# A change to a kernel

A Trainium2 kernel in raw Bass. Each change is traced through the code before it is run; then its result is given, and at the end why.

## The inputs

From the reference program:

~~~python
D_MODEL = 1024
BATCH = 1
SEQ = 256
DEPTH = 1
RET_WIDTH = D_MODEL
RET_HEADS = 8
RET_HEAD_DIM = RET_WIDTH // RET_HEADS
RET_CHUNK = 128
ROPE_BASE = 10000.0
LRU_WIDTH = D_MODEL
LRU_BLOCKS = 8
LRU_BLOCK_DIM = LRU_WIDTH // LRU_BLOCKS
LRU_C = 8.0
CONV_WIDTH = 4
MIX_WIDTH = RET_WIDTH + LRU_WIDTH
IN_SPLITS = (RET_WIDTH, 2 * RET_WIDTH, 3 * RET_WIDTH, 4 * RET_WIDTH, 4 * RET_WIDTH + LRU_WIDTH)
IN_WIDTH = 4 * RET_WIDTH + 2 * LRU_WIDTH
NORM_EPS = 1e-6
D_MIX = D_MODEL
HEAD_DIM = 64
ATTN_WIDTH = D_MIX // 2
CONV_WIDTH_2 = D_MIX // 4
POOL_WIDTH = D_MIX - ATTN_WIDTH - CONV_WIDTH_2
N_ATTN_HEADS = ATTN_WIDTH // HEAD_DIM
POOL_WINDOWS = (2, 4, 8, 16)
N_POOL_GROUPS = len(POOL_WINDOWS)
POOL_GROUP = POOL_WIDTH // N_POOL_GROUPS
CONV_K = 3
MOBA_BLOCK = 256
MOBA_TOP_K = 3
NUM_BUCKETS = 32
MAX_DISTANCE = 1024
D_FF = ((8 * D_MODEL // 3 + 255) // 256) * 256
IN_COLS = 3 * ATTN_WIDTH + 3 * CONV_WIDTH_2 + POOL_WIDTH
DEEPNORM_ALPHA = (2.0 * DEPTH) ** 0.25
def setup_inputs(seed=0):
    out = dict(first_inputs(seed))
    for name, value in second_inputs(seed + 1).items():
        if name != "x":
            out[name + "_2"] = value
    for name, value in third_inputs(seed + 2).items():
        if name != "x":
            out[name + "_3"] = value
    return out
def setup_inputs(seed=0):
    import zlib
    import numpy as np
    out = dict(_drawn_inputs(seed))
    spreads = {}
    factors = {'conv_b': 3.721,
     'gate_a_b': 8.0,
     'gate_x_b': 8.0,
     'mem_norm_3': 8.0,
     'ffn1_norm_3': 5.315,
     'xattn_norm_3': 8.0,
     'ffn2_norm_3': 5.523,
     'rwkv_w1_3': 8.0,
     'rwkv_w2_3': 8.0,
     'rwkv_a0_3': 6.872,
     'rwkv_k_k_3': 8.0,
     'rwkv_k_a_3': 5.341,
     'rwkv_ln_w_3': 6.423,
     'rwkv_ln_b_3': 8.0,
     'gmlp_v_norm_3': 33.467,
     'gmlp_b_s_3': 5.336}
    for name, (base, spread) in spreads.items():
        noise = np.random.default_rng([zlib.crc32(name.encode()), seed]).standard_normal(out[name].shape)
        drawn = base * np.exp(spread * noise) if base else spread * noise
        out[name] = __import__('jax').numpy.asarray(drawn.astype(out[name].dtype))
    for name, factor in factors.items():
        out[name] = (out[name] * factor).astype(out[name].dtype)
    return out
~~~

## The kernel

This version passes the check below. Parts that the changes do not touch are left out, as marked.

~~~python
import math
from contextlib import ExitStack
import numpy as np
import concourse.bass as bass
from concourse import mybir
F32 = mybir.dt.float32
ALU = mybir.AluOpType
ACT = mybir.ActivationFunctionType
AX = mybir.AxisListType
P = 128
T = 256
C = 1024
KB = C // P
UNITS = 6
UNIT = 2048
BANKS = 4
FF = 2816
FFI = FF // 256
# ... lines 19 to 33 stand in the diff
        unit, bank = unit + np_ + nd, bank + np_
    out["end"] = (unit, bank)
    return out
PLAN = plan()
# ... lines 38 to 126 left out
    def step(self, ins):
        self.n += 1
        ins.then_inc(self.sem, 1)
        self.eng.wait_ge(self.sem, self.n)
# ... lines 131 to 133 left out
        self.S = Sems(nc, ctx)
        def sb(name, shape):
            return ctx.enter_context(nc.sbuf_tensor("sb_" + name, shape, F32))
        self.ring = sb("ring", [P, UNITS, UNIT])
# ... lines 138 to 140 left out
        self.xn = sb("xn", [P, KB, T])
        self.sq = sb("sq", [P, KB, T])
        self.rstd = sb("rstd", [P, 512])
        self.std = sb("std", [P, 512])
        self.eps = sb("eps", [P, 4])
        self.th = sb("th", [P, 2, 512])
        self.t1 = sb("t1", [P, 2, 512])
        self.hid = sb("hid", [P, 2, 512])
        self.work = [sb(f"work{i}", [P, KB, T]) for i in range(NWORK)]
        self.small = sb("small", [P, 256])
        self.xg = self.work[6]
        self.gates = self.work[9][:, :, :].rearrange("p a b -> p (a b)")\
            .rearrange("p (g n o) -> p g n o", g=2, n=8)
        self.pad = sb("pad", [P, KB, T + 4])
        self.relb = sb("relb", [P, 8])
        self.relg = sb("relg", [8, 384])
        self.table = sb("table", [P, 8, 384])
        self.wpool = sb("wpool", [P, 2, P])
        self.ps = ctx.enter_context(nc.psum_tensor("ps", [P, 8, 512], F32))
# ... lines 160 to 164 left out
    def wait_loaded(self, eng, n, j=None):
        v = 16 * (n // UNITS + 1)
        eng.wait_ge(self.S[f"unit_loaded{n % UNITS}"], v if j is None else j * 16 + v)
    def wait_done(self, eng, n, j=None):
        v = n // UNITS + 1
        eng.wait_ge(self.S[f"unit_done{n % UNITS}"], v if j is None else j + v)
    def wait_read(self, eng, q, j=None):
        v = q // BANKS + 1
        eng.wait_ge(self.S[f"bank_read{q % BANKS}"], v if j is None else j + v)
    def bank(self, q):
        return self.ps[:, q % BANKS, :]
    def read(self, ins, q):
        ins.then_inc(self.S[f"bank_read{q % BANKS}"], 1)
# ... lines 178 to 204 left out
def norm_units(c, pe, name, k):
    n0, q0 = PLAN[name]
    first_unit(c, pe, n0, q0, c.xg, c.S["xg_ready"], 8 * GAINED.index(k))
    rms_tensor(c, pe, NK[k])
    p_unit(c, pe, n0 + 1, q0 + 1, c.xg)
    pe.wait_ge(c.S["xn_ready"], 8 * NK[k] + 8)
def d_unit(c, pe, n, x2, first, last, j=None):
    c.wait_loaded(pe, n, j)
    w = c.ring[:, n % UNITS, :].rearrange("p (k n) -> p k n", k=2)
    for m in range(KB):
        for k in range(2):
            mm = c.nc.tensor.matmul(c.ps[:, 4 + m // 2, (m % 2) * T:(m % 2) * T + T],
                                    w[:, k, m * P:m * P + P], x2(k),
                                    start=first and k == 0 and m % 2 == 0, stop=last and k == 1,
                                    skip_group_check=True)
        if last and m in (1, 3, 5):
            mm.then_inc(c.S["bank_complete"], 1)
    mm.then_inc(c.S[f"unit_done{n % UNITS}"], 1)
def rms_scalar(c, act, k, r):
    for b in range(4):
        act.wait_ge(c.S["h_ready"], 4 * r + b + 1)
        squares(c, k, b, c.h)
    rms_root(c, act, k)
# ... lines 228 to 238 left out
        mm = c.nc.tensor.matmul(c.ps[:, 4, 0:T], c.c("mean_c"), c.sq[:, b, :], start=b == 0, stop=b == KB - 1)
    mm.then_inc(c.S["mean_sq_ready"], 1)
def gain_blocks(c, b, gain, src):
    for m in (2 * b, 2 * b + 1):
        c.nc.vector.tensor_scalar(c.xg[:, m, :], src[:, m, :], c.p(*gain(m)), None, ALU.mult)\
            .then_inc(c.S["xg_ready"], 1)
# ... lines 245 to 254 left out
def rms_vector_gain(c, dve, k, gain, out, src):
    rms_recip(c, dve, k)
    for b in range(KB):
        c.nc.vector.scalar_tensor_tensor(out=out[:, b, :], in0=src[:, b, :], scalar=c.p(*gain(b)),
                                         in1=c.rstd[:, 0:T], op0=ALU.mult, op1=ALU.mult)\
            .then_inc(c.S["xn_ready"], 1)
def rescaled(c, dve, name, u, out):
    n0, q0 = PLAN[name]
    c.wait_done(dve, n0 + u)
    rstd = c.rstd[:, 0:T].rearrange("p (a t) -> p a t", a=1).to_broadcast([P, 2, T])
    c.read(c.nc.vector.tensor_tensor(out, c.bank(q0 + u).rearrange("p (m t) -> p m t", m=2), rstd, ALU.mult),
           q0 + u)
def wait_bank(c, dve, name, n, b):
    if b < 3:
        dve.wait_ge(c.S["bank_complete"], 3 * DPROJ.index(name) + b + 1)
    else:
        c.wait_done(dve, n)
def add_residual(c, dve, name, n, scale, gain=None):
    r = RESID.index(name)
    for b in range(4):
        wait_bank(c, dve, name, n, b)
        c.nc.vector.scalar_tensor_tensor(
            out=c.h[:, 2 * b:2 * b + 2, :], in0=c.ps[:, 4 + b, :].rearrange("p (m t) -> p m t", m=2),
            scalar=scale, in1=c.h[:, 2 * b:2 * b + 2, :], op0=ALU.mult, op1=ALU.add)\
            .then_inc(c.S["h_ready"], 1)
        dve.wait_ge(c.S["h_ready"], 4 * r + b + 1)
        if gain:
            gain_blocks(c, b, gain, c.h)
def gu_unit(n0, i):
    if i < 2:
        return n0 + 2 * i
    return n0 + 5 + 6 * ((i - 2) // 2) + 3 * (i % 2)
def d_unit_of(n0, i):
    if i == 0:
        return n0 + 4
# ... lines 290 to 296 stand in the diff
        p_unit(c, pe, n, q0 + 2 * i, x, j)
        p_unit(c, pe, n + 1, q0 + 2 * i + 1, x, j)
    def d(i, j=None):
# ... lines 300 to 309 stand in the diff
        gu(2, j)
        d(1, j)
        gu(3, j)
        d(2, j)
    gu(FFI - 1)
    d(FFI - 2)
    d(FFI - 1)
def ffn_loop(eng, body):
    body(0, None)
    body(1, None)
    with eng.Fori(0, (FFI - 3) // 2) as j:
# ... lines 321 to 372 stand in the diff
GAINED = [n for n in NORMS if n not in ("mem", "final")]
RESID = ["b1_out", "l0_ffn1", "rw_out", "l0_xo", "l0_ffn2",
         "l1_ffn1", "gm_out", "l1_xo", "l1_ffn2"]
HR = {name: 4 * i + 4 for i, name in enumerate(RESID)}
DPROJ = ["b1_out", "b2_out", "b2_ffn"] + RESID[1:]
def b1_scalar(c, act):
    S, nc, W = c.S, c.nc, c.work
# ... lines 380 to 383 left out
    n0, q0 = PLAN["b1_xlru"]
# ... lines 385 to 390 left out
    nc.scalar.activation(c.small[:, 8:16], c.small[:, 0:8], ACT.Exp, scale=-1.0).then_inc(S["b1_exp"], 1)
# ... lines 392 to 396 left out
        bank = c.ps[:, 6 + n % 2, :]
# ... lines 398 to 405 left out
    n0, q0 = PLAN["b1_q"]
# ... lines 407 to 413 left out
    n0, q0 = PLAN["b1_v"]
# ... lines 415 to 422 left out
    def gate(u):
# ... lines 424 to 430 left out
    for p in range(5):
# ... lines 432 to 439 left out
        if p < 4:
            act.wait_ge(S["b1_o"], p + 1)
            nc.scalar.activation(c.t1[:, 0, :], c.ps[:, 6, :], ACT.Copy).then_inc(S["b1_o_read"], 1)
# ... lines 443 to 446 left out
def b1_tensor(c, pe):
    S, nc, W = c.S, c.nc, c.work
# ... lines 449 to 451 left out
        n0, q0 = PLAN["b1_xlru"]
        p_unit(c, pe, n0 + u, q0 + u, c.xn)
    n0, q0 = PLAN["b1_q"]
    pe.wait_ge(S["con_loaded"], 16)
    def rotate(u):
# ... lines 457 to 459 left out
        nc.tensor.matmul(c.ps[:, 4 + u % 2, :], c.c("rot"), c.hid[:, u % 2, :], start=True, stop=True)\
# ... lines 461 to 467 stand in the diff
        for g in range(2):
            mm = nc.tensor.matmul(c.ps[:, 6 + n % 2, g * T:g * T + T], c.gates[:, g, n, :], W[5][:, n, :],
# ... lines 470 to 477 left out
    n0, q1 = PLAN["b1_v"]
# ... lines 479 to 525 left out
    n0, _ = PLAN["b1_out"]
    pe.wait_ge(S["b1_cen"], 4)
    pe.wait_ge(S["b1_var_read"], 4)
    for u in range(8):
        pe.wait_ge(S["b1_y"] if u < 4 else S["b1_y_lru"], u % 4 + 1)
        src = W[0] if u < 4 else W[7]
        d_unit(c, pe, n0 + u, lambda k: src[:, 2 * (u % 4) + k, :], u == 0, u == 7)
def b1_vector(c, dve, ch):
    S, nc, W = c.S, c.nc, c.work
# ... lines 535 to 560 left out
    ch.step(v.scalar_tensor_tensor(out=s[:, 40:48], in0=s[:, 40:48], scalar=2.0, in1=s[:, 16:24],
                                   op0=ALU.mult, op1=ALU.add))
# ... lines 563 to 568 left out
    def conv(b):
        _, q0 = PLAN["b1_xlru"]
# ... lines 571 to 580 left out
    def rotate(u):
        _, q0 = PLAN["b1_q"]
# ... lines 583 to 589 left out
        v.tensor_tensor(dst, dst, c.t1[:, u % 2, :], ALU.add).then_inc(S["b1_rotated"], 1)
    def decay(n):
        tmp = c.sq if n % 2 == 0 else W[8]
        e1, th, tf, e2 = (tmp[:, 2 + k, :] for k in range(4))
        dve.wait_ge(S["b1_gate_i"], n + 1)
        v.scalar_tensor_tensor(out=W[5][:, n, :], in0=tmp[:, 1, :], scalar=1.0, in1=W[5][:, n, :],
                               op0=ALU.add, op1=ALU.mult).then_inc(S["b1_ix"], 1)
        dve.wait_ge(S["b1_gate_ready"], 4 * n + 4)
        ch.step(v.scalar_tensor_tensor(out=W[6][:, n, :], in0=e1, scalar=1.0, in1=th,
                                       op0=ALU.add, op1=ALU.mult))
        ch.step(v.tensor_scalar(W[6][:, n, :], W[6][:, n, :], 1.0, None, ALU.add))
        v.scalar_tensor_tensor(out=W[7][:, n, :], in0=e2, scalar=1.0, in1=tf,
                               op0=ALU.add, op1=ALU.mult).then_inc(S["b1_gate_used"], 1)
# ... lines 603 to 610 left out
            decay(u - 5)
    for n in range(3, 8):
# ... lines 613 to 619 stand in the diff
        dve.wait_ge(S["b1_gate_tanh"], u + 1)
        c.read(v.scalar_tensor_tensor(out=dst, in0=c.th[:, u % 2, :], scalar=1.0, in1=c.bank(qg + u),
                                      op0=ALU.add, op1=ALU.mult), qg + u)
# ... lines 623 to 628 left out
        ch.step(v.scalar_tensor_tensor(out=W[0][sl], in0=W[0][sl], scalar=0.5, in1=W[9][sl],
                                       op0=ALU.mult, op1=ALU.mult))
# ... lines 631 to 672 left out
def at(v, step, j):
    return v if j is None else j * step + v
def ln_tensor(c, pe, k):
    S, mm = c.S, c.nc.tensor.matmul
# ... lines 677 to 679 left out
        ins = mm(c.ps[:, 4, 0:T], c.c("mean_c"), c.h[:, b, :], start=b == 0, stop=b == KB - 1)
# ... lines 681 to 684 left out
        ins = mm(c.ps[:, 5, 0:T], c.c("mean_c"), c.sq[:, b, :], start=b == 0, stop=b == KB - 1)
# ... lines 686 to 689 left out
    S = c.S
# ... lines 691 to 695 left out
    n0, q0 = PLAN[("mem_k", "mem_v")[k]]
# ... lines 697 to 701 left out
def ln_vector(c, dve, k, n, gain, bias, ch):
    S, v = c.S, c.nc.vector
# ... lines 704 to 716 left out
    for b in range(KB):
        dve.wait_ge(S["ln_sq"], k + 1)
        ch.step(v.scalar_tensor_tensor(out=c.h[:, b, :], in0=c.h[:, b, :], scalar=c.p(gain, b),
                                       in1=c.rstd[:, 0:T], op0=ALU.mult, op1=ALU.mult))
        v.tensor_scalar(c.h[:, b, :], c.h[:, b, :], c.p(bias, b), None, ALU.add).then_inc(S["ln_out"], 1)
# ... lines 722 to 735 left out
    return V
B2_UNITS = {1: "b2_pin", 2: "b2_cc", 4: "b2_cx", 6: "b2_cb"}
# ... lines 738 to 744 stand in the diff
    for name in ("b2_k", "b2_v"):
        n0, q0 = PLAN[name]
# ... lines 747 to 749 left out
            rms_tensor(c, pe, NK["mem"])
    pe.wait_ge(S["std_ready"], NK["mem"] + 1)
    _, qq = PLAN["b2_q"]
    pe.wait_ge(S["b2_bias_read"], 1)
    for s in range(11):
# ... lines 755 to 776 left out
        if s >= 3:
# ... lines 778 to 787 left out
            mm(c.ps[e:e + 64, 7, col:col + T], V.v[:, 0, 64 * hd:64 * hd + 64], pt[:, 0:T],
# ... lines 789 to 795 stand in the diff
    ins.then_inc(S["b2_pool_mm"], 1)
    n0, _ = PLAN["b2_out"]
# ... lines 798 to 803 left out
    pe.wait_ge(S["ln_out"], 8)
    ffn_tensor(c, pe, "b2_ffn", c.h)
    ln_tensor(c, pe, 1)
def mem_unit(c, pe, u):
    n0, q0 = PLAN["mem_k" if u < 4 else "mem_v"]
    if u == 0:
        pe.wait_ge(c.S["xn_ready"], 8 * NK["mem"] + 8)
# ... lines 811 to 817 stand in the diff
    for u in range(2, 6):
        if u == 4:
            rms_root(c, act, NK["mem"])
        c.wait_done(act, n0 + u)
        if u < 4:
            dst = (V.q if u < 2 else V.k)[:, 2 * (u % 2):2 * (u % 2) + 2, :]
            src = c.bank(q0 + u).rearrange("p (m t) -> p m t", m=2)
        else:
            dst = V.v[:, :, (u - 4) * 256:(u - 4) * 256 + 256]
            src = c.bank(q0 + u).rearrange("p (m n) -> p m n", m=2)
# ... lines 828 to 853 left out
    n0, q0 = PLAN["b2_ffn"]
    def body(i, j):
        for g in range(2):
            q = q0 + 2 * i + g
            c.wait_done(act, gu_unit(n0, i) + g, j)
            if i >= 2 and g == 0:
                c.wait_read(act, q0 + 2 * (i - 2) + 1, j)
            for m in range(2):
                blk = 2 * i + m + (22 if g == 0 else 0)
                col = lambda name, k: c.par[:, at(PCOL[name] + k, 4, j):at(PCOL[name] + k, 4, j) + 1] \
                    if j is None else c.par[:, bass.ds(at(PCOL[name] + k, 4, j), 1)]
                nc.scalar.activation(V.cv[2 * g + i % 2][:, m, :],
                                     c.bank(q)[:, m * T:m * T + T], ACT.Identity,
                                     scale=col("ffn_conv_w_2", 88 + blk), bias=col("ffn_conv_b_2", blk))\
                    .then_inc(S["b2_tap0"], 1)
        c.wait_read(act, q0 + 2 * i, j)
        nc.scalar.activation(c.th[:, i % 2, :], V.cv[i % 2].rearrange("p m t -> p (m t)"),
                             ACT.Tanh, scale=0.5).then_inc(S["b2_tanh"], 1)
    ffn_loop(act, body)
    ln_scalar(c, act, 1)
def b2_vector(c, dve, ch):
    S, nc, V = c.S, c.nc, b2_views(c)
# ... lines 876 to 879 left out
    v.tensor_tensor(c.relg[0:8, :], c.ps[0:8, 5, 0:384], c.c("future")[0:8, :], ALU.add)\
        .then_inc(S["b2_bias_read"], 1)
# ... lines 882 to 888 stand in the diff
        if i == 0:
            c.wait_read(dve, PLAN["b2_pin"][1])
        ch.step(v.tensor_copy(V.sums[i][:, :, 0:sh], src[:, :, 0:sh]))
        ch.step(v.tensor_tensor(V.sums[i][:, :, sh:T], src[:, :, sh:T], src[:, :, 0:T - sh], ALU.add))
    def pool_mixer():
# ... lines 894 to 898 left out
        v.tensor_tensor(V.pooled, V.pooled, V.pin, ALU.subtract).then_inc(S["b2_pooled"], 1)
# ... lines 900 to 951 left out
        ins = v.tensor_scalar(V.mix[:, 6 + b, :], c.ps[:, 5, b * T:b * T + T], c.p("pool_scale_2", b), None,
                              ALU.mult)
        ch.step(ins) if b == 0 else ins.then_inc(S["b2_pool"], 1)
    ln_vector(c, dve, 0, PLAN["b2_out"][0] + 3, "ln1_g_2", "ln1_b_2", ch)
    n0, q0 = PLAN["b2_ffn"]
    def body(i, j):
        for g in range(2):
            q = q0 + 2 * i + g
            for tap in (1, 2):
                for m in range(2):
                    blk = 2 * i + m + (22 if g == 0 else 0)
                    k = PCOL["ffn_conv_w_2"] + 44 * (2 - tap) + blk
                    w = c.par[:, k:k + 1] if j is None else c.par[:, bass.ds(at(k, 4, j), 1)]
                    cv = V.cv[2 * g + i % 2][:, m, tap:T]
                    if tap == 1:
                        dve.wait_ge(S["b2_tap0"], at(4 * i + 2 * g + 2, 8, j))
                    else:
                        dve.wait_ge(S["b2_tap"], at(7 * i + (4 if g else 0) + m + 1, 14, j))
                    ins = v.scalar_tensor_tensor(out=cv, in0=c.bank(q)[:, m * T:m * T + T - tap], scalar=w,
                                                 in1=cv, op0=ALU.mult, op1=ALU.add)
                    if g == 0 and tap == 2 and m == 1:
                        c.read(ins, q)
                    else:
                        ins.then_inc(S["b2_tap"], 1)
        dve.wait_ge(S["b2_tanh"], at(i + 1, 2, j))
        c.wait_read(dve, q0 + 2 * i, j)
        v.scalar_tensor_tensor(out=c.t1[:, i % 2, :], in0=c.th[:, i % 2, :], scalar=1.0,
                               in1=V.cv[i % 2].rearrange("p m t -> p (m t)"), op0=ALU.add, op1=ALU.mult)\
            .then_inc(S["b2_half"], 1)
        if i >= 2:
            c.wait_done(dve, d_unit_of(n0, i - 2), j)
        dve.wait_ge(S["b2_tap"], at(7 * i + 7, 14, j))
        dve.wait_ge(S["b2_half"], at(i + 1, 2, j))
        c.read(v.scalar_tensor_tensor(out=c.hid[:, i % 2, :], in0=c.t1[:, i % 2, :], scalar=0.5,
                                      in1=V.cv[2 + i % 2].rearrange("p m t -> p (m t)"),
                                      op0=ALU.mult, op1=ALU.mult), q0 + 2 * i + 1)
    dve.wait_ge(S["b2_o_read"], 4)
    ffn_loop(dve, body)
    ln_vector(c, dve, 1, PLAN["b2_ffn"][0] + 3 * FFI - 1, "ln2_g_2", "ln2_b_2", ch)
# ... lines 991 to 1007 stand in the diff
    norm_units(c, pe, f"l{i}_xq", f"l{i}_x")
    n0, q0 = PLAN[f"l{i}_xq"]
    for u in range(2, 4):
        p_unit(c, pe, n0 + u, q0 + u, c.xn)
    if i == 0:
        for u in range(4):
            c.wait_read(pe, PLAN["mem_k"][1] + u)
            c.wait_read(pe, PLAN["mem_v"][1] + u)
# ... lines 1016 to 1046 left out
    n0, _ = PLAN[f"l{i}_xo"]
# ... lines 1048 to 1050 left out
def xattn_scalar(c, act, i, r):
    S, nc, W = c.S, c.nc, c.work
    rms_scalar(c, act, NK[f"l{i}_x"], r)
    n0, q0 = PLAN[f"l{i}_xq"]
# ... lines 1055 to 1058 left out
    for s in range(7):
        if s < 4:
            act.wait_ge(S["x_max"], 4 * i + s + 1)
            for n in range(2):
                nc.scalar.activation(W[2][:, 2 * s + n, :], c.bank(q0 + s)[:, n * T:n * T + T], ACT.Exp,
                                     scale=1.0 / 16, bias=c.small[:, 4 * s + n:4 * s + n + 1],
# ... lines 1065 to 1080 left out
def xattn_vector(c, dve, i, ch, gain):
    S, W, v, m = c.S, c.work, c.nc.vector, c.small
# ... lines 1083 to 1085 left out
    _, q0 = PLAN[f"l{i}_xq"]
# ... lines 1087 to 1104 left out
    S, W, mm = c.S, c.work, c.nc.tensor.matmul
    norm_units(c, pe, "gm_u", "l1_mix")
    n1, _ = PLAN["gm_u"]
    for u in range(2, 8):
        p_unit(c, pe, n1 + u, PLAN["gm_u"][1] + u, c.xn)
    n0, q1 = PLAN["gm_v"]
# ... lines 1111 to 1124 left out
    n0, _ = PLAN["gm_out"]
# ... lines 1126 to 1130 left out
    S, nc, W = c.S, c.nc, c.work
# ... lines 1132 to 1142 left out
    n0, q0 = PLAN["gm_v"]
    for u in range(8):
        c.wait_done(act, n0 + u)
        bank = c.bank(q0 + u).rearrange("p (m n) -> p m n", m=2)
# ... lines 1147 to 1157 left out
    S, W, v, m = c.S, c.work, c.nc.vector, c.small
# ... lines 1159 to 1241 left out
        k = 12 + 12 * 4 + {"z": g, "q": 4 + g}[kind]
    return RW_VEC * n + k + 1
# ... lines 1244 to 1249 stand in the diff
        for u in range(4):
            if u == 0:
# ... lines 1252 to 1282 left out
    _, qv = PLAN["rw_v"]
# ... lines 1284 to 1286 left out
    for src, ready in ((W[2], ("rw_z_read", 24)), (W[4], ("rw_tilde", 2)), (W[1], ("rw_pool", 1))):
# ... lines 1288 to 1304 left out
    for n in range(2):
# ... lines 1306 to 1312 left out
        for g in range(4):
            for r in range(4):
                _, e, b = rw_head(4 * g + r)
# ... lines 1316 to 1442 left out
        ins = mm(c.ps[:, b // 2, (b % 2) * T:(b % 2) * T + T], c.c("mean_h"), W[7][:, b, :],
                 start=True, stop=True)
# ... lines 1445 to 1449 left out
        ins = mm(c.ps[:, 4 + b // 2, (b % 2) * T:(b % 2) * T + T], c.c("mean_h"), W[6][:, b, :],
                 start=True, stop=True)
        if b % 2:
            ins.then_inc(S["rw_var"], 1)
    n0, _ = PLAN["rw_out"]
# ... lines 1455 to 1459 left out
    S, nc, W, V = c.S, c.nc, c.work, rw_views(c)
# ... lines 1461 to 1463 left out
        n0, q0 = PLAN[name]
# ... lines 1465 to 1530 left out
def rw_vector(c, dve, ch, gain):
    S, W, V, v = c.S, c.work, rw_views(c), c.nc.vector
# ... lines 1533 to 1539 left out
        v.tensor_tensor(c.xn[:, b, :], c.xg[:, b, :], c.rstd[:, 0:T], ALU.mult).then_inc(S["xn_ready"], 1)
# ... lines 1541 to 1547 left out
    _, qk = PLAN["rw_k"]
# ... lines 1549 to 1564 left out
    _, qr = PLAN["rw_r"]
# ... lines 1566 to 1570 left out
        ins = v.tensor_tensor(W[3][:, b, :], c.xn[:, b, :], W[3][:, b, :], ALU.subtract)
# ... lines 1572 to 1576 left out
        ch.step(v.scalar_tensor_tensor(out=W[1][:, b, :], in0=W[6][:, b, :], scalar=1.0,
                                       in1=W[1][:, b, :], op0=ALU.add, op1=ALU.mult))
# ... lines 1579 to 1588 left out
    _, qv = PLAN["rw_v"]
# ... lines 1590 to 1597 left out
    def bank(g):
        return c.ps[:, g, :].rearrange("p (r t) -> p r t", r=4)
# ... lines 1600 to 1602 left out
    for n in range(2):
# ... lines 1604 to 1641 left out
        for cc in range(2):
            ci = 2 * n + cc
            if ci < 3:
                dve.wait_ge(S["rw_s"], ci + 1)
                end = V.pend[:, :, ci:ci + 1].to_broadcast([P, 8, 64])
                ch.step(v.tensor_tensor(V.state, V.state, c.ps[:, 6, :].rearrange("p (b i) -> p b i", b=8),
                                        ALU.add))
                v.tensor_tensor(V.state, V.state, end, ALU.mult).then_inc(S["rw_state"], 1)
# ... lines 1650 to 1663 left out
    for g in range(4):
# ... lines 1665 to 1670 left out
        v.tensor_tensor(W[7][sl], W[5][sl], V.bonus[sl], ALU.add).then_inc(S["rw_out"], 1)
    add_residual(c, dve, "rw_out", PLAN["rw_out"][0] + 3, 1.0, gain)
def b3_scalar(c, act):
    for b in range(4):
# ... lines 1675 to 1681 stand in the diff
    ffn3(c, "l1_ffn1", 2)[0](act, RESID.index("l0_ffn2"))
    gmlp_scalar(c, act, RESID.index("l1_ffn1"))
    xattn_scalar(c, act, 1, RESID.index("gm_out"))
    ffn3(c, "l1_ffn2", 3)[0](act, RESID.index("l1_xo"))
# ... lines 1686 to 1692 stand in the diff
    ffn3(c, "l1_ffn1", 2)[1](pe)
    gmlp_tensor(c, pe)
    xattn_tensor(c, pe, 1)
    ffn3(c, "l1_ffn2", 3)[1](pe)
    rms_tensor(c, pe, NK["final"])
# ... lines 1698 to 1704 stand in the diff
    ffn3(c, "l0_ffn1", 0)[2](dve, ch, gain_of("mix_norm_3", 0))
    rw_vector(c, dve, ch, gain_of("xattn_norm_3", 0))
# ... lines 1707 to 1716 left out
def build(nc, x, params, consts, late_consts, stream, decay, gates, rel_bias, w_pool, bias_rows, mem, lora1,
          lora_wa, lora_g, spatial, spatial_b, out):
    with ExitStack() as ctx:
        c = Ctx(nc, ctx, None)
        S = c.S
        block = ctx.enter_context(nc.Block())
        @block.sync
        def _(sp):
            sp.dma_start(c.h[:, :, :], x).then_inc(S["x_loaded"], 16)
            sp.dma_start(c.par[:, :], params).then_inc(S["par_loaded"], 16)
            for s in range(UNITS):
                sp.dma_start(c.ring[:, s, :], stream[s]).then_inc(S[f"unit_loaded{s}"], 16)
            with sp.Fori(1, N_UNITS // UNITS) as r:
                for s in range(UNITS):
                    unit = sp.snap(r * UNITS + s)
                    sp.wait_ge(S[f"unit_done{s}"], r)
                    sp.dma_start(c.ring[:, s, :], stream[bass.ds(unit, 1)].rearrange("a p n -> (a p) n"))\
                        .then_inc(S[f"unit_loaded{s}"], 16)
            for i in range(2):
                sp.wait_ge(S["xn_ready"], 8 * len(NORMS) - 4 + 4 * i)
                sp.dma_start(out[:, 4 * i:4 * i + 4, :], c.h[:, 4 * i:4 * i + 4, :]).then_inc(S["out_stored"], 16)
            sp.wait_ge(S["out_stored"], 32)
        @block.scalar
        def _(act):
# ... lines 1741 to 1747 stand in the diff
            b3_scalar(c, act)
        @block.tensor
        def _(pe):
# ... lines 1751 to 1754 left out
        def _(dve):
            ch = Chain(dve, S["vector_step"])
            b1_vector(c, dve, ch)
            b2_vector(c, dve, ch)
            b3_vector(c, dve, ch)
# ... lines 1760 to 1773 stand in the diff
            pool.dma_start(c.table[:, :, 0:P], skewed(flat, 127 + P, P)).then_inc(S["bias_loaded"], 16)
# ... lines 1775 to 1780 stand in the diff
            pool.dma_start(V.lora_wa, lora_wa).then_inc(S["lora_loaded"], 16)
# ... lines 1782 to 1786 left out
            nc.gpsimd.tensor_tensor(W[1][:, :, :], W[1][:, :, :], V.grow, ALU.mult).then_inc(S["rw_pool"], 1)
# ... lines 1788 to 1813 stand in the diff
    a = {k: np.asarray(v) for k, v in inputs.items()}
    w1 = a["w_in"]
    cut = [w1[:, i * C:(i + 1) * C] for i in range(6)]
    units = []
    for i in (4, 0, 1, 2, 3, 5):
        units += p_units(cut[i])
    units += d_units(a["w_out"])
    w2 = a["w_in_2"][0]
# ... lines 1822 to 1837 stand in the diff
    cols = []
    for name, width in PARAMS:
# ... lines 1840 to 1870 left out
~~~

## The check

Each version is built for the chip and then run in the instruction-level simulator with its race detector on. The run must end, and the outputs must be finite and agree with the reference within bounds. A version can fail by a data race, a semaphore race, a deadlock, NaN or inf, wrong values, a read of memory that it has not written, or a refusal by the build. The simulator fills memory that was never written with NaN and refuses most reads of bytes that still belong to an earlier tile.

## Change 1, to the kernel above

~~~diff
--- before.py
+++ after.py
@@ -19,15 +19,16 @@
 EPS = 1e-6
 def plan():
     ffn = ("ffn", 2 * FFI, FFI)
+    fast = ("fast", 2, 3 * FFI - 2)
     stages = [("b1_xlru", 4, 0), ("b1_q", 4, 0), ("b1_k", 4, 0), ("b1_v", 4, 0), ("b1_gret", 4, 0),
               ("b1_glru", 4, 0), ("b1_out", 0, 8),
               ("b2_q", 2, 0), ("b2_k", 2, 0), ("b2_v", 2, 0), ("b2_pin", 1, 0), ("b2_cc", 1, 0),
               ("b2_cx", 1, 0), ("b2_cb", 1, 0), ("b2_out", 0, 4), ("mem_k", 4, 0),
-              ("b2_ffn",) + ffn[1:], ("mem_v", 4, 0), ("l0_ffn1",) + ffn[1:],
+              ("b2_ffn",) + ffn[1:], ("mem_v", 4, 0), ("l0_ffn1",) + fast[1:],
               ("rw_r", 4, 0), ("rw_k", 4, 0), ("rw_v", 4, 0), ("rw_out", 0, 4),
-              ("l0_xq", 4, 0), ("l0_xo", 0, 4), ("l0_ffn2",) + ffn[1:],
-              ("l1_ffn1",) + ffn[1:], ("gm_u", 8, 0), ("gm_v", 8, 0), ("gm_out", 0, 8),
-              ("l1_xq", 4, 0), ("l1_xo", 0, 4), ("l1_ffn2",) + ffn[1:]]
+              ("l0_xq", 4, 0), ("l0_xo", 0, 4), ("l0_ffn2",) + fast[1:],
+              ("l1_ffn1",) + fast[1:], ("gm_u", 8, 0), ("gm_v", 8, 0), ("gm_out", 0, 8),
+              ("l1_xq", 4, 0), ("l1_xo", 0, 4), ("l1_ffn2",) + fast[1:]]
     unit, bank, out = 0, 0, {}
     for name, np_, nd in stages:
         out[name] = (unit, bank)
@@ -290,7 +291,7 @@
     if i == FFI - 1:
         return n0 + 3 * FFI - 1
     return n0 + 7 + 6 * ((i - 1) // 2) + 3 * ((i - 1) % 2)
-def ffn_tensor(c, pe, name, x, norm=None):
+def ffn_tensor(c, pe, name, x):
     n0, q0 = PLAN[name]
     def gu(i, j=None):
         n = gu_unit(n0, i)
@@ -300,10 +301,7 @@
         c.wait_read(pe, q0 + 2 * i + 1, j)
         x = c.hid[:, i % 2, :].rearrange("p (m t) -> p m t", m=2)
         d_unit(c, pe, d_unit_of(n0, i), lambda k: x[:, k, :], i == 0, i == FFI - 1, j)
-    if norm:
-        norm_units(c, pe, name, norm)
-    else:
-        gu(0)
+    gu(0)
     gu(1)
     d(0)
     with pe.Fori(0, (FFI - 3) // 2) as j:
@@ -321,52 +319,200 @@
         body(2, j)
         body(3, j)
     body(FFI - 1, None)
-def swiglu_scalar(c, act, name, f):
+FAST = ["l0_ffn1", "l0_ffn2", "l1_ffn1", "l1_ffn2"]
+FAST_UNITS = 3 * FFI - 2
+FAST_OUTS = 2 * (FFI - 1) + 4
+PREPS = 3
+def spread_count(f, i=-1):
+    return 4 * ((FFI + 1) * f + i + 1)
+def prep_tile(c, z):
+    if z % PREPS < 2:
+        flat = c.table[:, :, :].rearrange("p a b -> p (a b)")[:, 1536 * (z % PREPS):1536 * (z % PREPS) + 1536]
+    else:
+        flat = c.pad[:, :, :].rearrange("p a b -> p (a b)")[:, 0:1536]
+    return flat.rearrange("p (s k n) -> p s k n", s=3, k=4)
+def quarters(c, n):
+    w = c.ring[:, n % UNITS, :].rearrange("p (k j i n) -> p k j i n", k=4, j=2, i=2)
+    return [[w[:, :, j, i, :] for j in range(2)] for i in range(2)]
+def prepare_weights(c, pool, f):
+    S, v = c.S, c.nc.gpsimd
+    n0, _ = PLAN[FAST[f]]
+    for u in range(FAST_UNITS):
+        n, z = n0 + 2 + u, FAST_UNITS * f + u
+        a, s = quarters(c, n), prep_tile(c, z)
+        c.wait_loaded(pool, n)
+        if z >= PREPS:
+            back = FAST_UNITS * ((z - PREPS) // FAST_UNITS)
+            c.wait_done(pool, PLAN[FAST[(z - PREPS) // FAST_UNITS]][0] + 2 + z - PREPS - back)
+        v.tensor_tensor(s[:, 0], a[1][0], a[1][1], ALU.add).then_inc(S["fw_ready"], 1)
+        pool.wait_ge(S["fw_ready"], 4 * z + 1)
+        v.tensor_tensor(s[:, 1], s[:, 0], a[0][0], ALU.subtract).then_inc(S["fw_ready"], 1)
+        v.tensor_tensor(a[1][0], a[0][0], a[1][0], ALU.subtract).then_inc(S["fw_ready"], 1)
+        pool.wait_ge(S["fw_ready"], 4 * z + 2)
+        v.tensor_tensor(s[:, 2], a[0][1], s[:, 1], ALU.subtract).then_inc(S["fw_ready"], 1)
+def fast_bank(c, g, b):
+    return c.ps[:, 4 + 2 * (g % 2) + b, :]
+def fast_products(c, pe, n, z, pairs, xs, ts, g, first, last, before_t=None):
+    mm = c.nc.tensor.matmul
+    w = c.ring[:, n % UNITS, :].rearrange("p (k j i n) -> p k j i n", k=4, j=2, i=2)
+    s = prep_tile(c, z)
+    left = {"p1": lambda k: w[:, k, 0, 0, :], "p2": lambda k: w[:, k, 1, 0, :], "p4": lambda k: w[:, k, 1, 1, :],
+            "p7": lambda k: w[:, k, 0, 1, :], "p5": lambda k: s[:, 0, k, :], "p6": lambda k: s[:, 1, k, :],
+            "p3": lambda k: s[:, 2, k, :]}
+    right = {"p1": lambda k: xs(k, 0, 0), "p2": lambda k: xs(k, 1, 0), "p3": lambda k: xs(k, 1, 1),
+             "p5": lambda k: ts(k, 0), "p7": lambda k: ts(k, 1), "p6": lambda k: ts(k, 2), "p4": lambda k: ts(k, 3)}
+    for b, group in enumerate((("p1", "p2", "p6", "p3"), ("p5", "p7", "p4"))):
+        for i, p in enumerate(group):
+            if p == "p6" and before_t:
+                before_t()
+            for j, k in enumerate(pairs):
+                ins = mm(fast_bank(c, g, b)[:, i * P:i * P + P], left[p](k % 4), right[p](k),
+                         start=first and i == 0 and j == 0, stop=last and j == len(pairs) - 1,
+                         skip_group_check=True)
+        if last and b == 0:
+            ins.then_inc(c.S["fast_bank0"], 1)
+    return ins
+def ffn_view(c, i):
+    return (c.work[i // 4][:, 2 * (i % 4):2 * (i % 4) + 2, :].rearrange("p j t -> p (j t)"),
+            c.work[3 + i // 4][:, 2 * (i % 4):2 * (i % 4) + 2, :].rearrange("p j t -> p (j t)"))
+def fast_tensor(c, pe, name, f):
+    S = c.S
     n0, q0 = PLAN[name]
-    def body(i, j):
+    norm_units(c, pe, name, name)
+    xt = c.work[7][:, :, :].rearrange("p a b -> p (a b)").rearrange("p (s k t) -> p s k t", s=4, k=4)
+    g = FAST_OUTS * f
+    def free(g):
+        if g >= 2:
+            pe.wait_ge(S["fast_read"], g - 1)
+    for u in range(2, 2 * FFI):
+        z = FAST_UNITS * f + u - 2
+        pe.wait_ge(S["fw_ready"], 4 * z + 4)
+        free(g)
+        fast_products(c, pe, n0 + u, z, range(4),
+                      lambda k, j, t: c.xn[:, 2 * k + j, t * P:t * P + P], lambda k, m: xt[:, m, k, :],
+                      g, True, True, (lambda: pe.wait_ge(S["spread"], spread_count(f) + 4)) if u == 2 else None)\
+            .then_inc(S[f"unit_done{(n0 + u) % UNITS}"], 1)
+        g += 1
+    hid = [ffn_view(c, i) for i in range(FFI)]
+    def h_x(k, j, t):
+        return hid[k % FFI][0][:, j * T + t * P:j * T + t * P + P]
+    def h_t(k, m):
+        return hid[k % FFI][1][:, m * P:m * P + P]
+    for u in range(FFI):
+        n, z = n0 + 2 * FFI + u, FAST_UNITS * f + 2 * FFI - 2 + u
+        pe.wait_ge(S["fw_ready"], 4 * z + 4)
+        at = 4 * u
+        while at < 4 * u + 4:
+            np_ = at // FFI
+            pairs = range(at, min(4 * u + 4, FFI * np_ + FFI))
+            if at % FFI == 0:
+                free(g)
+            if np_ == 0:
+                pe.wait_ge(S["spread"], spread_count(f, pairs[-1]) + 4)
+            end = pairs[-1] % FFI == FFI - 1
+            ins = fast_products(c, pe, n, z, pairs, h_x, h_t, g, at % FFI == 0, end)
+            if end and np_ < 3:
+                ins.then_inc(S["bank_complete"], 1)
+            g += end
+            at = pairs[-1] + 1
+        ins.then_inc(S[f"unit_done{n % UNITS}"], 1)
+def fast_scalar(c, act, name, f):
+    S, nc = c.S, c.nc
+    _, q0 = PLAN[name]
+    g = FAST_OUTS * f
+    def first(g):
+        act.wait_ge(S["fast_bank0"], g + 1)
+        nc.scalar.activation(first_product(c, g), fast_bank(c, g, 0)[:, 0:P], ACT.Copy).then_inc(S["fast_p1"], 1)
+    for i in range(FFI):
         if i == 0:
             c.wait_read(act, q0)
-            src = c.t1[:, 0, :]
         else:
-            c.wait_done(act, gu_unit(n0, i), j)
-            src = c.bank(q0 + 2 * i)
+            first(g)
+            act.wait_ge(S["fast_read"], g + 1)
         if i >= 2:
-            c.wait_read(act, q0 + 2 * (i - 2) + 1, j)
-        c.nc.scalar.activation(c.th[:, i % 2, :], src, ACT.Tanh, scale=0.5)\
-            .then_inc(c.S[f"tanh_ready{i % 2}"], 1)
-    ffn_loop(act, body)
-def tanh_count(f, i):
-    return f * ((FFI + 1) // 2 if i % 2 == 0 else FFI // 2) + i // 2 + 1
-def swiglu_vector(c, dve, name, f, ch):
+            act.wait_ge(S["spread"], spread_count(f, i - 2) + 1)
+        nc.scalar.activation(c.th[:, i % 2, :], c.t1[:, i % 2, :], ACT.Tanh, scale=0.5)\
+            .then_inc(S["tanh_ready"], 1)
+        if i:
+            first(g + 1)
+            g += 2
+    for b in range(4):
+        first(g + b)
+def first_product(c, g):
+    return (c.std, c.rstd)[g % 2][:, T:T + P]
+def fast_sum(c, dve, g, out, complete, ch):
+    v, S = c.nc.vector, c.S
+    two = c.ps[:, 4 + 2 * (g % 2):6 + 2 * (g % 2), :].rearrange("p b n -> p (b n)")
+    dve.wait_ge(S["fast_p1"], g + 1)
+    p1 = first_product(c, g).rearrange("p (a t) -> p a t", a=1).to_broadcast([P, 2, P])
+    ch.step(v.tensor_tensor(out.rearrange("p (a t) -> p a t", a=4)[:, 0:4:3, :],
+                            two[:, P:3 * P].rearrange("p (a t) -> p a t", a=2), p1, ALU.add))
+    complete()
+    u2 = out[:, 3 * P:4 * P].rearrange("p (a t) -> p a t", a=1).to_broadcast([P, 2, P])
+    ch.step(v.tensor_tensor(out[:, P:3 * P].rearrange("p (a t) -> p a t", a=2),
+                            two[:, 4 * P:6 * P].rearrange("p (a t) -> p a t", a=2), u2, ALU.add))
+    ch.step(v.tensor_tensor(out[:, 3 * P:4 * P], two[:, 4 * P:5 * P], out[:, 2 * P:3 * P], ALU.add))
+    mid = out[:, P:3 * P].rearrange("p (a t) -> p a t", a=2)
+    v.tensor_tensor(mid, two.rearrange("p (a t) -> p a t", a=8)[:, 3:7:3, :], mid, ALU.add)\
+        .then_inc(S["fast_read"], 1)
+def fast_vector(c, dve, name, f, ch):
+    S, v = c.S, c.nc.vector
     n0, q0 = PLAN[name]
-    def first(v):
-        rescaled(c, dve, name, 0, c.t1[:, 0, :].rearrange("p (m t) -> p m t", m=2))
-        c.wait_done(dve, n0 + 1)
-        rstd = c.rstd[:, 0:T].rearrange("p (a t) -> p a t", a=1).to_broadcast([P, 2, T])
-        ch.step(c.nc.vector.tensor_tensor(c.hid[:, 0, :].rearrange("p (m t) -> p m t", m=2),
-                                          c.bank(q0 + 1).rearrange("p (m t) -> p m t", m=2), rstd, ALU.mult))
-        dve.wait_ge(c.S["tanh_ready0"], v)
-        ch.step(c.nc.vector.scalar_tensor_tensor(out=c.t1[:, 0, :], in0=c.th[:, 0, :], scalar=1.0,
-                                                 in1=c.t1[:, 0, :], op0=ALU.add, op1=ALU.mult))
-        c.read(c.nc.vector.scalar_tensor_tensor(out=c.hid[:, 0, :], in0=c.t1[:, 0, :], scalar=0.5,
-                                                in1=c.hid[:, 0, :], op0=ALU.mult, op1=ALU.mult), q0 + 1)
-    def body(i, j):
-        v = tanh_count(f, i)
+    g = FAST_OUTS * f
+    x = c.xn[:, :, :].rearrange("p (k j) (h t) -> p k j h t", j=2, h=2)
+    xt = c.work[7][:, :, :].rearrange("p a b -> p (a b)").rearrange("p (s k t) -> p s k t", s=4, k=4)
+    dve.wait_ge(S["xn_ready"], 8 * NK[name] + 8)
+    b = [[x[:, :, j, h, :] for h in range(2)] for j in range(2)]
+    v.tensor_tensor(xt[:, 0], b[0][1], b[0][0], ALU.subtract).then_inc(S["spread"], 1)
+    v.tensor_tensor(xt[:, 1], b[1][1], b[0][1], ALU.subtract).then_inc(S["spread"], 1)
+    dve.wait_ge(S["spread"], spread_count(f) + 1)
+    v.tensor_tensor(xt[:, 2], b[1][1], xt[:, 0], ALU.subtract).then_inc(S["spread"], 1)
+    dve.wait_ge(S["spread"], spread_count(f) + 3)
+    v.tensor_tensor(xt[:, 3], b[1][0], xt[:, 2], ALU.subtract).then_inc(S["spread"], 1)
+    for i in range(FFI):
+        gate, up = c.t1[:, i % 2, :], c.hid[:, i % 2, :]
         if i == 0:
-            first(v)
-            return
-        dve.wait_ge(c.S[f"tanh_ready{i % 2}"], v if j is None else j + v)
-        c.read(c.nc.vector.scalar_tensor_tensor(
-            out=c.t1[:, i % 2, :], in0=c.th[:, i % 2, :], scalar=1.0, in1=c.bank(q0 + 2 * i),
-            op0=ALU.add, op1=ALU.mult), q0 + 2 * i)
-        c.wait_done(dve, gu_unit(n0, i) + 1, j)
-        if i >= 2:
-            c.wait_done(dve, d_unit_of(n0, i - 2), j)
-        c.wait_read(dve, q0 + 2 * i, j)
-        c.read(c.nc.vector.scalar_tensor_tensor(
-            out=c.hid[:, i % 2, :], in0=c.t1[:, i % 2, :], scalar=0.5, in1=c.bank(q0 + 2 * i + 1),
-            op0=ALU.mult, op1=ALU.mult), q0 + 2 * i + 1)
-    ffn_loop(dve, body)
+            rescaled(c, dve, name, 0, gate.rearrange("p (m t) -> p m t", m=2))
+            rescaled(c, dve, name, 1, up.rearrange("p (m t) -> p m t", m=2))
+            c.wait_read(dve, q0 + 1)
+        else:
+            fast_sum(c, dve, g, gate, lambda: c.wait_done(dve, n0 + 2 * i), ch)
+            fast_sum(c, dve, g + 1, up, lambda: c.wait_done(dve, n0 + 2 * i + 1), ch)
+            dve.wait_ge(S["fast_read"], g + 2)
+            g += 2
+        dve.wait_ge(S["tanh_ready"], FFI * f + i + 1)
+        ch.step(v.scalar_tensor_tensor(out=gate, in0=c.th[:, i % 2, :], scalar=1.0, in1=gate,
+                                       op0=ALU.add, op1=ALU.mult))
+        y, yt = ffn_view(c, i)
+        k = spread_count(f, i)
+        v.scalar_tensor_tensor(out=y, in0=gate, scalar=0.5, in1=up, op0=ALU.mult, op1=ALU.mult)\
+            .then_inc(S["spread"], 1)
+        dve.wait_ge(S["spread"], k + 1)
+        y4, yt4 = (t.rearrange("p (a t) -> p a t", a=4) for t in (y, yt))
+        v.tensor_tensor(yt4[:, 0:2, :], y4[:, 1:4:2, :], y4[:, 0:2, :], ALU.subtract).then_inc(S["spread"], 1)
+        dve.wait_ge(S["spread"], k + 2)
+        v.tensor_tensor(yt4[:, 2, :], y4[:, 3, :], yt4[:, 0, :], ALU.subtract).then_inc(S["spread"], 1)
+        dve.wait_ge(S["spread"], k + 3)
+        v.tensor_tensor(yt4[:, 3, :], y4[:, 2, :], yt4[:, 2, :], ALU.subtract).then_inc(S["spread"], 1)
+def fast_residual(c, dve, name, f, scale, gain, ch):
+    S, r = c.S, RESID.index(name)
+    g = FAST_OUTS * f + 2 * (FFI - 1)
+    def complete(b):
+        if b < 3:
+            dve.wait_ge(S["bank_complete"], 3 * DPROJ.index(name) + b + 1)
+        else:
+            c.wait_done(dve, PLAN[name][0] + 3 * FFI - 1)
+    for b in range(4):
+        out = c.t1[:, b % 2, :]
+        fast_sum(c, dve, g + b, out, lambda: complete(b), ch)
+        dve.wait_ge(S["fast_read"], g + b + 1)
+        c.nc.vector.scalar_tensor_tensor(
+            out=c.h[:, 2 * b:2 * b + 2, :], in0=out.rearrange("p (m t) -> p m t", m=2),
+            scalar=scale, in1=c.h[:, 2 * b:2 * b + 2, :], op0=ALU.mult, op1=ALU.add)\
+            .then_inc(S["h_ready"], 1)
+        dve.wait_ge(S["h_ready"], 4 * r + b + 1)
+        if gain:
+            gain_blocks(c, b, gain, c.h)
 NORMS = ["b1_in", "b1_out", "mem", "l0_ffn1", "l0_mix", "l0_x", "l0_ffn2",
          "l1_ffn1", "l1_mix", "l1_x", "l1_ffn2", "final"]
 NK = {name: i for i, name in enumerate(NORMS)}
@@ -461,7 +607,7 @@
             .then_inc(S["b1_rot_mm"], 1)
     def lru_gates(n):
         if n == 0:
-            pe.wait_ge(S["gates_loaded"], 16)
+            pe.wait_ge(S["decay_loaded"], 32)
         pe.wait_ge(S["b1_conv"], n + 1)
         if n >= 2:
             pe.wait_ge(S["b1_gate_i"], n - 1)
@@ -613,7 +759,7 @@
         decay(n)
     prob = c.hid[:, :, :].rearrange("p a b -> p (a b)").rearrange("p (a b) -> p a b", a=2)
     dec = c.table
-    dve.wait_ge(S["decay_loaded"], 16)
+    dve.wait_ge(S["decay_loaded"], 32)
     _, qg = PLAN["b1_gret"]
     def gate(u):
         dst = W[3 + u // 4][:, 2 * (u % 4):2 * (u % 4) + 2, :].rearrange("p a b -> p (a b)")
@@ -738,7 +884,7 @@
 def b2_tensor(c, pe):
     S, nc, V, mm = c.S, c.nc, b2_views(c), c.nc.tensor.matmul
     norm_units(c, pe, "b2_q", "b1_out")
-    pe.wait_ge(S["relb_loaded"], 16)
+    pe.wait_ge(S["relb_loaded"], 32)
     pe.wait_ge(S["rstd_ready"], NK["b1_out"] + 1)
     mm(c.ps[0:8, 5, 0:384], c.relb[0:32, :], c.c("bucket_hot")[0:32, :], start=True, stop=True)\
         .then_inc(S["b2_bias_mm"], 1)
@@ -789,7 +935,7 @@
                start=True, stop=False, skip_group_check=True)
             mm(c.ps[e:e + 64, 7, col + P:col + T], V.v[:, 1, 64 * hd:64 * hd + 64], pt[:, T:T + P],
                start=False, stop=True, skip_group_check=True).then_inc(S["b2_o"], 1)
-    pe.wait_ge(S["wpool_loaded"], 16)
+    pe.wait_ge(S["relb_loaded"], 32)
     pe.wait_ge(S["b2_pooled"], 1)
     for b in range(2):
         ins = mm(c.ps[:, 5, b * T:b * T + T], c.wpool[:, b, :], V.pooled[:, b, :], start=True, stop=True)
@@ -811,7 +957,7 @@
     p_unit(c, pe, n0 + u % 4, q0 + u % 4, c.work[7], token_major=u >= 4)
 def b2_scalar(c, act):
     S, nc, V = c.S, c.nc, b2_views(c)
-    act.wait_ge(S["mem_loaded"], 16)
+    act.wait_ge(S["late_loaded"], 16)
     for b in range(4):
         squares(c, NK["mem"], b, c.work[7])
     n0, q0 = PLAN["b2_q"]
@@ -882,7 +1028,7 @@
     c.wait_read(dve, PLAN["b2_q"][1] + 1)
     rms_vector_gain(c, dve, NK["mem"], lambda b: ("mem_norm_3", b), c.work[7], c.work[7])
     bias = c.table
-    dve.wait_ge(S["bias_loaded"], 32)
+    dve.wait_ge(S["bias_loaded"], 48)
     m = c.small
     def moving_sum(i):
         sh, src = 2 ** i, V.sums[i - 1] if i else V.pin
@@ -991,17 +1137,15 @@
 def token_view(w):
     return w[:, :, :].rearrange("p a b -> p (a b)").rearrange("p (m n) -> p m n", m=2)
 def ffn3(c, name, f):
-    k = NK[name]
-    last = PLAN[name][0] + 3 * FFI - 1
     def scalar(act, r):
-        rms_scalar(c, act, k, r)
-        swiglu_scalar(c, act, name, f)
+        rms_scalar(c, act, NK[name], r)
+        fast_scalar(c, act, name, f)
     def tensor(pe):
-        ffn_tensor(c, pe, name, c.xn, name)
+        fast_tensor(c, pe, name, f)
     def vector(dve, ch, gain):
         rms_vector(c, dve, name, c.xn)
-        swiglu_vector(c, dve, name, f, ch)
-        add_residual(c, dve, name, last, 0.5, gain)
+        fast_vector(c, dve, name, f, ch)
+        fast_residual(c, dve, name, f, 0.5, gain, ch)
     return scalar, tensor, vector
 def xattn_tensor(c, pe, i):
     S, nc, W, mm = c.S, c.nc, c.work, c.nc.tensor.matmul
@@ -1244,6 +1388,7 @@
 def rw_tensor(c, pe):
     S, nc, W, V, mm = c.S, c.nc, c.work, rw_views(c), c.nc.tensor.matmul
     tr = nc.tensor.transpose
+    pe.wait_ge(S["h_ready"], HR["l0_ffn1"] - 1)
     rms_tensor(c, pe, NK["l0_mix"])
     for i, name in enumerate(("rw_r", "rw_k", "rw_v")):
         n0, q0 = PLAN[name]
@@ -1675,7 +1820,7 @@
         act.wait_ge(c.S["ln_out"], 8 + 2 * b + 2)
         squares(c, NK["l0_ffn1"], b, c.h)
     rms_root(c, act, NK["l0_ffn1"])
-    swiglu_scalar(c, act, "l0_ffn1", 0)
+    fast_scalar(c, act, "l0_ffn1", 0)
     rw_scalar(c, act, RESID.index("l0_ffn1"))
     xattn_scalar(c, act, 0, RESID.index("rw_out"))
     ffn3(c, "l0_ffn2", 1)[0](act, RESID.index("l0_xo"))
@@ -1686,7 +1831,7 @@
     rms_scalar(c, act, NK["final"], RESID.index("l1_ffn2"))
 def b3_tensor(c, pe):
     ffn3(c, "l0_ffn1", 0)[1](pe)
-    pe.wait_ge(c.S["late_loaded"], 16)
+    pe.wait_ge(c.S["late_loaded"], 32)
     rw_tensor(c, pe)
     xattn_tensor(c, pe, 0)
     ffn3(c, "l0_ffn2", 1)[1](pe)
@@ -1698,7 +1843,7 @@
 def gain_of(name, layer):
     return lambda b: (name, 8 * layer + b)
 def b3_vector(c, dve, ch):
-    dve.wait_ge(c.S["late_loaded"], 16)
+    dve.wait_ge(c.S["late_loaded"], 32)
     dve.wait_ge(c.S["ln_out"], 16)
     for b in range(4):
         gain_blocks(c, b, gain_of("ffn1_norm_3", 0), c.h)
@@ -1741,7 +1886,7 @@
             act.dma_start(c.con[:, 0:N_COMMON], consts[:, 0:N_COMMON]).then_inc(S["common_loaded"], 16)
             act.dma_start(c.con[:, N_COMMON:consts.shape[1]], consts[:, N_COMMON:]).then_inc(S["con_loaded"], 16)
             act.dma_start(c.table[:, :, :], decay).then_inc(S["decay_loaded"], 16)
-            act.dma_start(c.gates[:, :, :, :], gates).then_inc(S["gates_loaded"], 16)
+            act.dma_start(c.gates[:, :, :, :], gates).then_inc(S["decay_loaded"], 16)
             act.wait_ge(S["b1_pad"], 1)
             b1_scalar(c, act)
             b2_scalar(c, act)
@@ -1760,14 +1905,14 @@
         @block.gpsimd
         def _(pool):
             pool.dma_start(c.relb[0:32, :], rel_bias).then_inc(S["relb_loaded"], 16)
-            pool.dma_start(c.wpool[:, :, :], w_pool).then_inc(S["wpool_loaded"], 16)
+            pool.dma_start(c.wpool[:, :, :], w_pool).then_inc(S["relb_loaded"], 16)
             pool.wait_ge(S["h_ready"], HR["b1_out"])
-            pool.dma_start(c.work[7][:, :, :], mem).then_inc(S["mem_loaded"], 16)
+            pool.dma_start(c.work[7][:, :, :], mem).then_inc(S["late_loaded"], 16)
             pool.wait_ge(S["b2_bias_read"], 1)
             pool.dma_start(bias_rows.rearrange("h p y -> h p y"),
                            c.relg[0:8, :].rearrange("h (a y) -> h a y", a=1).to_broadcast([8, P, 384]))\
-                .then_inc(S["bias_stored"], 16)
-            pool.wait_ge(S["bias_stored"], 16)
+                .then_inc(S["bias_loaded"], 16)
+            pool.wait_ge(S["bias_loaded"], 16)
             pool.wait_ge(S["b1_prob"], 8)
             flat = bias_rows.rearrange("h p y -> (h p y)")
             pool.dma_start(c.table[:, :, P:384], skewed(flat, 127, T)).then_inc(S["bias_loaded"], 16)
@@ -1775,6 +1920,8 @@
             pool.wait_ge(S["b2_bias_read"], 1)
             pool.wait_ge(S["b2_pooled"], 1)
             pool.dma_start(c.con[:, N_COMMON:N_COMMON + N_LATE], late_consts).then_inc(S["late_loaded"], 16)
+            pool.wait_ge(S["ln_out"], 8)
+            prepare_weights(c, pool, 0)
             V = rw_views(c)
             pool.wait_ge(S["h_ready"], HR["l0_ffn1"])
             pool.dma_start(V.lora1, lora1).then_inc(S["lora_loaded"], 16)
@@ -1788,26 +1935,33 @@
             pool.wait_ge(S["rw_exp"], 3)
             nc.gpsimd.tensor_tensor(W[7][:, :, :], W[7][:, :, :], W[6][:, :, :], ALU.mult)\
                 .then_inc(S["rw_pool"], 1)
-            pool.wait_ge(S["h_ready"], HR["l0_xo"])
+            pool.wait_ge(S["h_ready"], HR["rw_out"])
+            prepare_weights(c, pool, 1)
+            prepare_weights(c, pool, 2)
+            pool.wait_ge(S["h_ready"], HR["l1_ffn1"])
             pool.dma_start(c.work[2][:, :, :], spatial).then_inc(S["gm_loaded"], 16)
             pool.dma_start(c.work[3][:, :, :].rearrange("p a b -> p (a b)"),
                            spatial_b.rearrange("(a n) -> a n", a=1).to_broadcast([P, 2048]))\
                 .then_inc(S["gm_loaded"], 16)
+            prepare_weights(c, pool, 3)
 def p_units(w):
     n = w.shape[1] // 256
     return [u for u in w.reshape(KB, P, n, 256).transpose(2, 1, 0, 3).reshape(n, P, UNIT)]
 def d_units(w):
     n = w.shape[0] // 256
     return [u for u in w.reshape(n, 2, P, C).transpose(0, 2, 1, 3).reshape(n, P, UNIT)]
-def ffn_units(w_in, w_out, gate_first=True):
-    g, u, d = p_units(w_in[:, :FF]), p_units(w_in[:, FF:]), d_units(w_out)
-    if not gate_first:
-        g, u = u, g
+def ffn_units(w_in, w_out):
+    u, g, d = p_units(w_in[:, :FF]), p_units(w_in[:, FF:]), d_units(w_out)
     out = [g[0], u[0], g[1], u[1], d[0]]
     for j in range((FFI - 3) // 2):
         i = 2 * j + 2
         out += [g[i], u[i], d[i - 1], g[i + 1], u[i + 1], d[i]]
     return out + [g[FFI - 1], u[FFI - 1], d[FFI - 2], d[FFI - 1]]
+def fast_units(w_in, w_out):
+    g, u = p_units(w_in[:, :FF]), p_units(w_in[:, FF:])
+    blocks = w_out.reshape(2 * FFI, P, 4, 256).transpose(2, 0, 1, 3).reshape(FFI, 8, P, 256)
+    d = [x for x in blocks.transpose(0, 2, 1, 3).reshape(FFI, P, UNIT)]
+    return [x for pair in zip(g, u) for x in pair] + d
 def kernel(**inputs):
     import concourse.bacc as bacc
     from concourse.bass_utils import run_bass_kernel_spmd as run
@@ -1822,16 +1976,16 @@
     mixers = p_units(w2)
     units += mixers[:6] + [mixers[9], mixers[7], mixers[8], mixers[6]] + d_units(a["w_out_2"][0])
     mem_units = p_units(a["mem_w_kv_3"])
-    units += mem_units[:4] + ffn_units(a["w_up_2"][0], a["w_down_2"][0], False) + mem_units[4:]
+    units += mem_units[:4] + ffn_units(a["w_up_2"][0], a["w_down_2"][0]) + mem_units[4:]
     for i in range(2):
-        units += ffn_units(a["ffn1_w_in_3"][i], a["ffn1_w_out_3"][i])
+        units += fast_units(a["ffn1_w_in_3"][i], a["ffn1_w_out_3"][i])
         if i == 0:
             units += p_units(a["rwkv_w_rkv_3"][0]) + d_units(a["rwkv_w_o_3"][0])
         else:
             uv = a["gmlp_w_uv_3"][0]
             units += p_units(uv) + d_units(a["gmlp_w_o_3"][0])
         units += p_units(a["xattn_wq_3"][i]) + d_units(a["xattn_wo_3"][i])
-        units += ffn_units(a["ffn2_w_in_3"][i], a["ffn2_w_out_3"][i])
+        units += fast_units(a["ffn2_w_in_3"][i], a["ffn2_w_out_3"][i])
     while len(units) < N_UNITS:
         units.append(np.zeros((P, UNIT), np.float32))
     arrays = {"stream": np.stack(units)}
~~~

### Trace

1. Hunks in order.
- `plan()`: four FFN stages become `("fast", 2, 31)`, which is two ring-bank units and 31 others, 33 in all.
- `ffn_tensor`: loses `norm`.
- The swiglu functions give way to a Winograd 2x2 scheme: `prepare_weights` (gpsimd; `ring`, `table`, `pad`, `fw_ready`), `fast_products` (PSUM banks 4..7), `fast_scalar` (`std`/`rstd` columns 256..383, `fast_p1`), `fast_sum`, `fast_vector` (`spread`, `work[0..5]`, `work[7]`) and `fast_residual`.
- Semaphores merge: gates into `decay_loaded` (32), wpool into `relb_loaded` (32), mem into `late_loaded` (16, then 32), bias store into `bias_loaded` (16, then 48).
- `rw_tensor` gains a wait on `h_ready` of `HR["l0_ffn1"] - 1`.
- Pool gains its prepare calls, and host packing gains `fast_units`.

2. Merged semaphores. `decay_loaded` and `relb_loaded` get two DMAs of 16 each and every printed wait is 32, the full total. `bias_loaded`: the store adds 16, `pool.wait_ge(S["bias_loaded"], 16)` precedes both table loads, and the DVE waits 48. These counts hold.

3. Could `late_loaded >= 16` on ScalarE be met by the late-constants DMA? That DMA follows `pool.wait_ge(S["b2_pooled"], 1)`. The DVE runs `rms_vector_gain` for `mem` earlier in `b2_vector`, and that needs ScalarE's mem root, which follows ScalarE's wait. So the second 16 comes after the first wait has passed.

4. Algebra. `s0=a10+a11`, `s1=s0-a00`, in-place `a10=a00-a10`, `s2=a01-s1`. Right side: `T1=b01-b00`, `T3=b11-b01`, `T2=b11-T1`, and slot 3 is `b10-T2`, the negated T4. Bank order is p1,p2,p6,p3 | p5,p7,p4. `fast_sum` forms C11 and U2, then U4 and U3, then C22=U3+P5, and adds p3 and p4 (slice 3:7:3 gives 3 and 6). All four quadrants are right, and the p4 sign agrees with the negated T4.

5. Gpsimd step. Before op 2 the wait is 4z+1; before op 4 it is 4z+2; PE waits 4z+4. Op 3 overwrites `a[1][0]` after op 1 has completed. Sizes: `table` has 3072 elements, exactly two slots of 1536; `pad` has 8*260=2080, at least 1536. Slot reuse waits for `unit_done` of z-3. The operands are SBUF fp32, legal for gpsimd. Other views that may share these buffers are left out.

6. Down units. 88 blocks make 11 units of 8, four pairs each. For u=2, `at`=8: pairs 8..10 close panel 0, then pair 11 opens panel 1 with hid[0]. `k % 4` gives 0,1,2,3, matching the unit. `start` falls on the first product of each bank only, so its clear of the bank's has_written bits happens before the others accumulate. Panels 0..2 increment `bank_complete` (3 per name); panel 3 uses `unit_done` of n0+32.

7. Counters. `FAST_OUTS` = 24. `free(g)` waits for `fast_read` at g-1, so sums up to g-2 are done and banks 4+2(g%2) are free. ScalarE's slot for `first_product` is protected by the same chain through `fast_bank0`. `spread` advances 48 per FFN: 4 for the input and 44 for hidden tiles; `spread_count(f, i)` agrees. ScalarE's reuse of `th` waits for the y of i-2.

8. What follows the four panels? With g = 24f+20, residual panels 0 and 2 use banks 4,5 and panels 1 and 3 use banks 6,7. Formerly panel b occupied only bank 4+b, so bank 4 was free once residual block 0 was done. Now bank 4 also holds panel 2. The next norm's mean writes `c.ps[:, 4, 0:T]` with `start=b == 0`. Is that write ordered after the DVE's `fast_sum` of g+2?

9. After `l0_ffn1` the new line `pe.wait_ge(S["h_ready"], HR["l0_ffn1"] - 1)` requires residual blocks 0..2, so panel 2 has been read. After `l0_xo`, `l0_ffn2` and `l1_ffn1`, PE enters `norm_units`, whose `first_unit` takes `xg` under `xg_ready` before `rms_tensor`. It multiplies all eight gained blocks, which come from `gain_blocks` after each residual. Its body is left out, but its operands need those blocks.

10. After `l1_ffn2` the tensor code is `ffn3(c, "l1_ffn2", 3)[1](pe)` and then directly `rms_tensor(c, pe, NK["final"])`. No `norm_units` and no `h_ready` wait stands between. The numbers are f=3, g=92..95; panel 94 is in banks 4,5. PE's last `free` is for g=95: `fast_read >= 94`, which covers sums 0..93 and not 94.

11. Chain to the first mean matmul: ScalarE finishes `first(95)`, then `rms_scalar` waits `h_ready` 4*8+1 = 33 (block 0) and squares block 0. The mean for b=0 reads only `c.sq[:, 0, :]`. The DVE's sum of panel 94 follows `h_ready` 34 in its own program. It reads `two[:, P:3*P]`, bank 4 columns 128..383, while the mean writes columns 0..255. ScalarE's own bank-4 read in `first(94)` precedes its squares, so only the DVE access is open. No line in this chain waits for `fast_read` 95 or `h_ready` 35.

12. Does timing close it? PE's panel 95 usually gives the DVE time to finish sum 94, but no semaphore states this. The head of `rms_tensor`, with its wait on the squares, is left out. Were it one wait for all eight blocks, the order would exist; the per-block `squares` loop and the wait added in `rw_tensor` for the same bank point to per-block waits. The Trainium skill's PSUM page states that engines must be semaphore-guarded by bank and quadrant, and that a PE write colliding with a VectorE read is an error.

13. Remaining places. `t1[b % 2]` reuse in `fast_residual` follows `h_ready` of b-2. Gpsimd's `prepare_weights(1)` and `(2)` wait for units the ring delivers in order, and the spatial load after them feeds `gm_loaded`, which is needed only after `l1_ffn1`; no cycle appears.

14. Weighing: algebra, counts and merged semaphores hold. The open fault is bank 4 at the final norm, PE's mean write against the DVE's read of panel 94. The rw path has a wait for exactly this and the final path has none. Expected result: a data race reported in PSUM, with correct values likely otherwise. The doubt is the unseen wait inside `rms_tensor`.

Verdict before the run: it fails with a data race (chance of passing: 27 in 100).

### Result

The version failed with a data race.

~~~text
PsumBankConflict: PSUM bank conflict (core 0): PE WRITE(ps) and the earlier DVE READ(ps) both use PSUM bank 4, partitions 0-31, and nothing orders them: the earlier instruction is DVE instruction #1712 and engine PE is only synchronized with DVE instructions through #1707.
Prior Instruction I-13043 : DVE TensorTensor wait:S[vector_step]>=611 out=[dt.float32@sb_t1_set+128:[[1024, 128], [1, 256]]] in=[dt.float32@ps_set+2432:[[4096, 128], [384, 2], [1, 128]], dt.float32@sb_t1_set+128:[[1024, 128], [1, 256]]] op=AluOpType.add  update:S[fast_read]++1
Current Instruction I-9509 :  PE Matmult wait:S[sq_ready]>=45 out=[dt.float32@ps_set+2048:[[4096, 128], [1, 256]]] in=[dt.float32@sb_sq_set:[[2048, 128], [1, 256]], dt.float32@sb_con_set+128:[[2816, 128], [1, 128]]] start_tensor_calc=True stop_tensor_calc=False tile_size=(128, 128) tile_position=(0, 0) 
~~~

## Trying a fix

Steps 8, 10 and 11 found it: `sq_ready` 45 is 4*11+1, the final norm's first block; `ps` offset 2432 is `two` column 384, read in sum 94. Progress through #1707 fits `free(95)`; #1712 is unordered. PE needs residual block 2's `h_ready`, 35.

~~~diff
--- before.py
+++ after.py
@@ -1840,4 +1840,5 @@
     xattn_tensor(c, pe, 1)
     ffn3(c, "l1_ffn2", 3)[1](pe)
+    pe.wait_ge(c.S["h_ready"], HR["l1_ffn2"] - 1)
     rms_tensor(c, pe, NK["final"])
 def gain_of(name, layer):
~~~

`HR["l1_ffn2"] - 1` is 35, and residual block 2 adds it after the DVE has waited for `fast_read` 95, so panel 94's read of bank 4 precedes the mean. The residual needs only products that PE has already issued, so the wait makes no cycle. Increment 36 follows the DVE's own wait for 35. The later fast norms pass through `xg_ready`. The remaining risk is a later fault or wrong values that this one hid. Chance of passing: 90 in 100.

The patched version passed the check.

The pass confirms that the wait orders the final mean after sum 94, and it shows no second fault; the patched version was not run on a chip. The patch cures the fault. It gives up the overlap of the first mean products with residual blocks 1 and 2; `fast_read` 95 would state the bank's order more narrowly. That the other norms are covered through `xg_ready` rests on the left-out body of `first_unit`.

## Why change 1 failed

The deciding rule, from the message and the Trainium skill's PSUM page, is that PSUM accesses of two engines must be kept apart by bank and 32-partition quadrant, not only by address. Here the first read of sum 94 also shares columns 128 to 255 with the mean's write, so the order is needed by address too. Before the change `add_residual` read only bank 4 for block 0, so the block-0 `h_ready` already freed that bank. By the same page a PE write that meets a VectorE read in one bank and quadrant raises an error, and the read mostly returns wrong data. The result on a chip would be harmed if the two overlap; no run shows how often.

The trace in hindsight. Steps 8, 10 and 11 decided it, and they hold.

Step 11 named the first read of sum 94, columns 128 to 383. The message names the last one, whose bank-4 part is columns 384 to 511. Both belong to the same unordered sum.

Step 12 left open the unseen wait in `rms_tensor`; the message's wait for `sq_ready` settles it as per block. Steps 5 and 9 rest partly on left-out views and the body of `first_unit`, and step 3 on a left-out order of calls. The pass of the patched version shows no fault in them.

To carry over. When a change puts further output panels into a PSUM bank, check at every following stage, the final one included, that another engine's next access to that bank and quadrant is ordered after the read of the last panel held there.
